# A change to a kernel

A Trainium2 kernel in Tile for eight cores. Each change is traced through the code before it is run; then its result is given, and at the end why.

## The inputs

From the reference program:

~~~python
D_MODEL = 1024
BATCH = 1
SEQ = 2048
DEPTH = 1
S5_WIDTH = D_MODEL
S5_GROUP = 16
S5_GROUPS = S5_WIDTH // S5_GROUP
S5_STATE = 64
SSD_HEAD_DIM = 64
SSD_WIDTH = D_MODEL
SSD_HEADS = SSD_WIDTH // SSD_HEAD_DIM
SSD_GROUPS = 2
SSD_STATE = 128
SSD_CONV = 4
SSD_CHUNK = 128
SSD_CONV_DIM = SSD_WIDTH + 2 * SSD_GROUPS * SSD_STATE
MIX_WIDTH = S5_WIDTH + SSD_WIDTH
IN_PROJ = S5_WIDTH + SSD_WIDTH + SSD_CONV_DIM + SSD_HEADS
IN_SPLITS = (S5_WIDTH, S5_WIDTH + SSD_WIDTH, S5_WIDTH + SSD_WIDTH + SSD_CONV_DIM)
FFN_HIDDEN = ((8 * D_MODEL + 3 * 256 - 1) // (3 * 256)) * 256
EPS = 1e-6
kernel_name = 'hybrid_s5_ssd_parallel_heads'
_first_inputs = setup_float32
_narrow_inputs = setup_float32
~~~

## The kernel

This version passes the check below.

~~~python
import functools
import math
import numpy as np
import concourse.bass as bass
from concourse import mybir
from concourse.libnrt import PhysicalAddress, get_dma_mask_from_physical, logical_to_physical_core_id
from concourse.kernels.custom_comms.operand import DstId, remote_transfer
from concourse.kernels.custom_comms.mesh import (
    tile_mesh_allgather_device,
    tile_mesh_alltoall_device,
)
ACT = mybir.ActivationFunctionType
ALU = mybir.AluOpType
F32 = mybir.dt.float32
BF = mybir.dt.bfloat16
ALL = ("core_a", "core_b", "hbm")
GROUPS = [list(range(8))]
EPS = 1e-6
TWO_PI = 2.0 * math.pi
C1 = 6.28125
C2 = TWO_PI - C1
MAGIC = 12582912.0
PI_F = 3.1415925
TURN = 6.283185
NB4 = 19
def input_shard_spec():
    g = (None, ALL, None)
    return {
        "s5_lam_re": g,
        "s5_lam_im": g,
        "s5_log_step": (None, ALL),
        "s5_b_re": (None, ALL, None, None),
        "s5_b_im": (None, ALL, None, None),
        "s5_c_re": (None, ALL, None, None),
        "s5_c_im": (None, ALL, None, None),
        "s5_d": (None, ALL),
    }
def kernel(tc, ins, outs):
    nc = tc.nc
    import ml_dtypes
    out = outs[0]
    V, S, G, T = nc.vector, nc.scalar, nc.gpsimd, nc.tensor
    ar = np.arange(128)
    ident_np = np.eye(128, dtype=np.float32)
    u_np = (ar[:, None] <= ar[None, :]).astype(np.float32)
    sl_np = (ar[:, None] > ar[None, :]).astype(np.float32)
    cbf = nc.inline_tensor(
        np.concatenate([ident_np, u_np, sl_np, np.ones((128, 128), np.float32)], axis=1).astype(ml_dtypes.bfloat16),
        name="const_bf",
    )
    kv = np.zeros((128, 17 + 16 + 128 + 66 + 66), np.float32)
    kv[:, 0:17] = np.arange(17)
    kv[:, 17:33] = 15 - np.arange(16)
    kv[:, 33:161] = np.arange(128)
    top = ar < 64
    o = 161
    for a, b, steps in ((0.25, 0.5, kv[0, 0:17]), (0.5, 0.75, kv[0, 0:17]), (0.25, 0.0, kv[0, 17:33]), (0.5, 0.25, kv[0, 17:33])):
        n = len(steps)
        kv[:, o : o + n] = steps
        kv[:, o + 66 : o + 66 + n] = np.where(top, a, b)[:, None]
        o += n
    cf = nc.inline_tensor(np.concatenate([kv, u_np, np.ones((128, 128), np.float32), sl_np], axis=1), name="const_f")
    NKV = kv.shape[1]
    pt = np.zeros((8, 16), np.float32)
    for r in range(8):
        pt[r, 0:8] = np.arange(8) < r
        pt[r, 8] = r > 0
    ptab = nc.inline_tensor(pt, name="pid_tab")
    pools = []
    order = tc.manual_schedule(engines={mybir.EngineType.PE, mybir.EngineType.Activation, mybir.EngineType.DVE, mybir.EngineType.Pool, mybir.EngineType.SP})
    order.__enter__()
    def sb(name, bufs=1):
        p = tc.sbuf_pool(name=name, bufs=bufs)
        pools.append(p)
        return p.__enter__()
    cst = sb("cst")
    wp = sb("wp", 6)
    act = sb("act")
    prm = sb("prm")
    ps = tc.psum_pool(name="ps", bufs=5)
    psp = ps.__enter__()
    pt_ = tc.psum_pool(name="pst", bufs=2)
    ptp = pt_.__enter__()
    pa_ = tc.psum_pool(name="psa", bufs=1)
    pap = pa_.__enter__()
    turn = [0, 0]
    def mm():
        turn[0] += 1
        return psp.tile([128, 512], F32, name="mm", tag=f"mm{turn[0] % 5}", bufs=1)
    def tp():
        turn[1] += 1
        return ptp.tile([128, 1024], BF, name="tp", tag=f"tp{turn[1] % 2}", bufs=1)
    def b4(name, shape=(128, 2, 1024), dt=BF):
        return act.tile(list(shape), dt, name=name, tag="b4", bufs=NB4)
    def c2(name, shape=(128, 1024), dt=BF):
        return act.tile(list(shape), dt, name=name, tag="c2", bufs=5)
    def k1(name):
        return act.tile([128, 256], F32, name=name, tag="k1", bufs=5)
    def take(gen, n):
        for _ in range(n):
            if next(gen, gen) is gen:
                return
    def drain(gen):
        for _ in gen:
            pass
    nhalf = cst.tile([128, 4], F32, name="nhalf")
    G.memset(nhalf[:], -0.5)
    ss = act.tile([128, 3], F32, name="ss")
    G.memset(ss[:], 0.0)
    warm = act.tile([128, 1], F32, name="warm")
    V.memset(warm[:], 0.0)
    hp = prm.tile([128, 1], F32, name="hp")
    V.memset(hp[:], math.pi / 2)
    S.activation(warm[:], warm[:], ACT.Exp)
    wz = act.tile([128, 512], BF, name="wz")
    V.memset(wz[:], 0.0)
    pz_ = mm()
    for _ in range(8):
        T.matmul(pz_[:], wz[:, 0:128], wz[:], start=True, stop=True)
    W3 = b4("W3", (128, 8, 256))
    V.memset(W3[:], 0.0)
    pid = nc.sync.partition_id()
    x = ins["x"]
    xr = b4("xr")
    for t in range(2):
        nc.sync.dma_start(out=xr[:, t, :], in_=x[0, bass.ds(pid * 256 + t * 128, 128), :])
    win = ins["w_in"][0].rearrange("(k p) n -> p k n", p=128)
    def wtile(src, cols, parts=1):
        t = wp.tile([128, 8, 512], BF, name="w")
        n = 8 // parts
        for i in range(parts):
            nc.sync.dma_start(out=t[:, i * n : i * n + n, 0:cols], in_=src[:, i * n : i * n + n, :])
        return t
    w_u = [wtile(win[:, :, 0:512], 512, 2)]
    xh = c2("xh", (3, 1024))
    nc.sync.dma_start(out=xh[:], in_=x[0, bass.ds((pid * 256 + 2045) % 2048, 3), :])
    ptb = cst.tile([128, 16], F32, name="ptb")
    nc.sync.dma_start(out=ptb[:], in_=ptab[bass.ds(pid, 1), :].to_broadcast([128, 16]))
    w_u.append(wtile(win[:, :, 512:1024], 512, 2))
    cfb = cst.tile([128, NKV + 384], F32, name="cfb")
    nc.gpsimd.dma_start(out=cfb[:, 0:NKV], in_=cf[:, 0:NKV])
    cb = cst.tile([128, 512], BF, name="cb")
    nc.scalar.dma_start(out=cb[:], in_=cbf[:, :])
    ident, umask, slow, ones = cb[:, 0:128], cb[:, 128:256], cb[:, 256:384], cb[:, 384:512]
    off = {"norm_mix": 0, "s5_lam_re": 8, "s5_lam_im": 16, "ssd_conv_w": 24, "ssd_conv_b": 72}
    offB = {"s5_norm": 0, "ssd_norm": 8, "norm_ffn": 16, "s5_b_glu": 24}
    vecN = act.tile([24, 128], BF, name="vecN")
    vecA = act.tile([60, 128], BF, name="vecA")
    vecB = act.tile([32, 128], BF, name="vecB")
    def rows(ap):
        return ap.rearrange("(r c) -> r c", c=128)
    nc.scalar.dma_start(out=vecN[0:8, :], in_=rows(ins["norm_mix"][0]))
    for nm in ("s5_lam_re", "s5_lam_im"):
        o = off[nm]
        nc.scalar.dma_start(out=vecN[o : o + 8, :].rearrange("r (d n) -> r d n", d=2), in_=ins[nm][0].unsqueeze(1).to_broadcast([8, 2, 64]))
    stb = prm.tile([128, 8], BF, name="stb")
    nc.gpsimd.dma_start(out=stb[:], in_=ins["s5_log_step"][:, :].to_broadcast([128, 8]))
    nc.gpsimd.dma_start(out=vecA[48:60, :], in_=rows(ins["ssd_conv_b"][0]))
    nc.gpsimd.dma_start(out=vecA[0:48, :], in_=rows(ins["ssd_conv_w"][0].rearrange("k c -> (k c)")))
    uf, onesf, slf = (cfb[:, NKV + 128 * i : NKV + 128 * i + 128] for i in range(3))
    rowb = cst.tile([1, 1568], BF, name="rowb")
    nc.gpsimd.dma_start(out=rowb[:, 1536:1552], in_=ins["ssd_dt_bias"][:, :])
    hb = cst.tile([128, 32], BF, name="hb")
    nc.gpsimd.dma_start(out=hb[:, 0:16], in_=ins["ssd_a_log"][:, :].to_broadcast([128, 16]))
    Bp = prm.tile([128, 2, 8, 16], BF, name="Bp")
    for i, nm in enumerate(("s5_b_re", "s5_b_im")):
        for d in range(2):
            nc.sync.dma_start(out=Bp[d * 64 : d * 64 + 64, i], in_=ins[nm][0].rearrange("g p h -> p g h"))
    Cn = prm.tile([128, 2, 128], BF, name="Cn")
    for i, nm in enumerate(("s5_c_re", "s5_c_im")):
        nc.sync.dma_start(out=Cn[:, i, :].rearrange("r (d n) -> r d n", d=2), in_=ins[nm][0].rearrange("g h p -> (g h) p").unsqueeze(1).to_broadcast([128, 2, 64]))
    wdt = cst.tile([128, 8, 16], BF, name="wdt")
    nc.sync.dma_start(out=wdt[:], in_=win[:, :, 3584:3600])
    w_x = [None] * 3
    for i in (2, 0):
        if i == 0:
            nc.sync.dma_start(out=cfb[:, NKV:], in_=cf[:, NKV:])
        w_x[i] = wtile(win[:, :, 2048 + i * 512 : 2048 + (i + 1) * 512], 512)
    dsk = prm.tile([16, 128], BF, name="dsk")
    nc.sync.dma_start(out=dsk[:], in_=ins["s5_d"][:, :].to_broadcast([16, 128]))
    nc.sync.dma_start(out=rowb[:, 0:1536], in_=ins["ssd_conv_b"][:, :])
    nc.sync.dma_start(out=hb[:, 16:32], in_=ins["ssd_d"][:, :].to_broadcast([128, 16]))
    gates = prm.tile([1, 8, 8], BF, name="gates")
    def gate(i, src):
        nc.sync.dma_start(out=gates[:, i, :], in_=src)
    junk = act.tile([128, 1024], BF, name="junk")
    step = prm.tile([128, 8], F32, name="step")
    for t in range(2):
        S.activation(junk[:], xr[:, t, :], ACT.Square, accum_out=ss[:, t : t + 1])
        if t == 0:
            S.activation(step[:], stb[:], ACT.Exp)
    rs = act.tile([128, 3], F32, name="rs")
    vt = cst.tile([128, 84], F32, name="vt")
    pv = tp()
    T.transpose(pv[:, 0:24], vecN[:], ident[0:24, 0:24])
    V.tensor_copy(out=vt[:, 0:24], in_=pv[:, 0:24])
    vt2 = cst.tile([128, 32], F32, name="vt2")
    def vcol(nm, i):
        return vt[:, off[nm] + i : off[nm] + i + 1] if nm in off else vt2[:, offB[nm] + i : offB[nm] + i + 1]
    xhn = c2("xhn", (3, 1024))
    xnT = b4("xnT", (128, 8, 260))
    xT = b4("xT", (128, 8, 256))
    xg = b4("xg", (128, 8, 256))
    rb = b4("rb", (128, 1024), F32)
    rsb = rb[:, 384:640]
    G.memset(rb[:, 0:128], 1.0)
    px = [tp(), tp()]
    for t in range(2):
        for k in range(8):
            o = (k % 4) * 256 + t * 128
            T.transpose(px[k // 4][:, o : o + 128], xr[:, t, k * 128 : (k + 1) * 128], ident)
    for _ in range(3):
        T.matmul(pz_[:], wz[:, 0:128], wz[:], start=True, stop=True)
    for k in range(4):
        V.tensor_scalar(xg[:, k, :], px[0][:, k * 256 : k * 256 + 256], vcol("norm_mix", k), None, ALU.mult)
        S.activation(xg[:, 4 + k, :], px[1][:, k * 256 : k * 256 + 256], ACT.Copy, scale=vcol("norm_mix", 4 + k))
    V.tensor_scalar(rs[:, 0:2], ss[:, 0:2], 1.0 / 1024, EPS, ALU.mult, ALU.add)
    G.tensor_tensor(rs[:, 0:2], rs[:, 0:2], nhalf[:, 0:2], ALU.pow)
    for i in range(2):
        V.tensor_copy(out=xT[:, i * 2 : i * 2 + 2, :].rearrange("p a b -> p (a b)"), in_=px[0][:, i * 512 : i * 512 + 512])
        S.copy(out=xT[:, 4 + i * 2 : 6 + i * 2, :].rearrange("p a b -> p (a b)"), in_=px[1][:, i * 512 : i * 512 + 512])
    for t in range(2):
        V.tensor_scalar(rb[:, 128 + t * 128 : 256 + t * 128], ident, rs[:, t : t + 1], None, ALU.mult)
    N = {}
    sph = c2("sph")
    cph = c2("cph")
    def s5_params():
        lr = vt[:, 8:16]
        li = vt[:, 16:24]
        e1 = prm.tile([128, 8], F32, name="e1")
        ang = prm.tile([128, 8], F32, name="ang")
        V.tensor_mul(ang[:], li, step[:])
        V.tensor_mul(e1[:], lr, step[:])
        mag = prm.tile([128, 8, 33], F32, name="mag")
        kvec = cfb[:, 0:33].unsqueeze(1).to_broadcast([128, 8, 33])
        V.tensor_tensor(mag[:], e1[:].unsqueeze(2).to_broadcast([128, 8, 33]), kvec, ALU.mult)
        yield
        S.activation(mag[:], mag[:], ACT.Exp)
        sm = prm.tile([128, 8], F32, name="sm")
        th = prm.tile([128, 8], F32, name="th")
        V.tensor_scalar(sm[:], ang[:], 1.0 / TWO_PI, MAGIC, ALU.mult, ALU.add)
        V.tensor_scalar(sm[:], sm[:], MAGIC, None, ALU.subtract)
        V.scalar_tensor_tensor(th[:], sm[:], -C1, ang[:], ALU.mult, ALU.add)
        yield
        V.scalar_tensor_tensor(th[:], sm[:], -C2, th[:], ALU.mult, ALU.add)
        V.tensor_scalar(th[:], th[:], PI_F, -PI_F, ALU.min, ALU.max)
        tht = prm.tile([128, 8], F32, name="tht")
        V.tensor_scalar(tht[:], th[:], 1.0 / TWO_PI, None, ALU.mult)
        args = prm.tile([128, 8, 66], F32, name="args")
        G.tensor_tensor(args[:], tht[:].unsqueeze(2).to_broadcast([128, 8, 66]), cfb[:, 161:227].unsqueeze(1).to_broadcast([128, 8, 66]), ALU.mult)
        G.tensor_tensor(args[:], args[:], cfb[:, 227:293].unsqueeze(1).to_broadcast([128, 8, 66]), ALU.add)
        yield
        t16 = prm.tile([128, 8], F32, name="t16")
        V.tensor_scalar(t16[:], tht[:], 16.0, None, ALU.mult)
        V.tensor_scalar(sm[:], t16[:], MAGIC, MAGIC, ALU.add, ALU.subtract)
        V.tensor_tensor(t16[:], t16[:], sm[:], ALU.subtract)
        phi = b4("phi", (128, 8, 128), F32)
        prn = b4("prn", (128, 1024), F32)
        pf = phi[:].rearrange("p g c -> p (g c)")
        G.tensor_tensor(phi[:], t16[:].unsqueeze(2).to_broadcast([128, 8, 128]), cfb[:, 33:161].unsqueeze(1).to_broadcast([128, 8, 128]), ALU.mult)
        yield
        af = args[:].rearrange("p a b -> p (a b)")
        rnd = b4("rnd", (128, 528), F32)
        V.tensor_scalar(rnd[:], af, MAGIC, MAGIC, ALU.add, ALU.subtract)
        V.tensor_tensor(af, af, rnd[:], ALU.subtract)
        sc = prm.tile([128, 16, 8], F32, name="sc")
        sn, cs, nr, q0 = (sc[:, i, :] for i in range(4))
        S.activation(warm[:], warm[:], ACT.Silu)
        S.activation(sn, th[:], ACT.Sin)
        S.activation(q0, th[:], ACT.Abs)
        S.activation(cs, q0, ACT.Sin, bias=hp[:], scale=-1.0)
        S.activation(af, af, ACT.Sin, scale=TURN)
        lam = vt[:, 8:24].rearrange("p (a g) -> p a g", a=2)
        den2, den, ee, pr, cc = (sc[:, 4:6, :], sc[:, 6, :], sc[:, 7:10, :], sc[:, 10:14, :], sc[:, 14:16, :])
        V.tensor_mul(den2, lam, lam)
        V.tensor_add(den, den2[:, 0], den2[:, 1])
        V.reciprocal(den, den)
        V.tensor_scalar(prn[:], pf, MAGIC, MAGIC, ALU.add, ALU.subtract)
        G.tensor_tensor(pf, pf, prn[:], ALU.subtract)
        yield
        m1 = mag[:, :, 1]
        V.tensor_tensor(nr, cs, m1, ALU.mult)
        V.tensor_tensor(ee[:, 1], sn, m1, ALU.mult)
        V.tensor_scalar(ee[:, 0:3:2], nr.unsqueeze(1).to_broadcast([128, 2, 8]), 1.0, None, ALU.subtract)
        V.tensor_tensor(pr[:, 0:2], ee[:, 0:2], lam, ALU.mult)
        V.tensor_tensor(pr[:, 2:4], ee[:, 1:3], lam, ALU.mult)
        V.tensor_tensor(cc[:, 0], pr[:, 0], pr[:, 1], ALU.add)
        V.tensor_tensor(cc[:, 1], pr[:, 2], pr[:, 3], ALU.subtract)
        V.tensor_tensor(cc, cc, den.unsqueeze(1).to_broadcast([128, 2, 8]), ALU.mult)
        yield
        S.activation(sph[:], pf, ACT.Sin, scale=TURN)
        S.activation(pf, pf, ACT.Abs)
        S.activation(cph[:], pf, ACT.Sin, bias=hp[:], scale=-TURN)
        yield
        PQ1 = args[:, :, 34:66]
        V.tensor_tensor(PQ1.rearrange("p g (a k) -> p g a k", a=2), PQ1.rearrange("p g (a k) -> p g a k", a=2), mag[:, :, 17:33].unsqueeze(2).to_broadcast([128, 8, 2, 16]), ALU.mult)
        H = prm.tile([128, 2, 8, 16], BF, name="H")
        hq = b4("hq", (128, 2, 8, 32), F32)
        for i in range(2):
            V.tensor_tensor(hq[:, i], PQ1, cc[:, i].unsqueeze(2).to_broadcast([128, 8, 32]), ALU.mult)
        V.tensor_tensor(H[:, 0], hq[:, 0, :, 0:16], hq[:, 1, :, 16:32], ALU.add)
        V.tensor_tensor(H[:, 1], hq[:, 0, :, 16:32], hq[:, 1, :, 0:16], ALU.subtract)
        yield
        PQ = prm.tile([128, 8, 34], BF, name="PQ")
        V.tensor_tensor(PQ[:].rearrange("p g (a k) -> p g a k", a=2), args[:, :, 0:34].rearrange("p g (a k) -> p g a k", a=2), mag[:, :, 0:17].unsqueeze(2).to_broadcast([128, 8, 2, 17]), ALU.mult)
        def cmul(dst, Xe, Ye, A, B, n, op, engs):
            t = b4("cm", (128, 8, n, 16))
            sh = [128, 8, n, 16]
            engs[0].tensor_tensor(dst[:], Xe.unsqueeze(3).to_broadcast(sh), A.unsqueeze(2).to_broadcast(sh), ALU.mult)
            engs[1].tensor_tensor(t[:], Ye.unsqueeze(3).to_broadcast(sh), B.unsqueeze(2).to_broadcast(sh), ALU.mult)
            yield
            V.tensor_tensor(dst[:], dst[:], t[:], op)
            yield
        W1t = N["W1t"] = b4("W1t", (128, 8, 16, 16))
        W2a = N["W2a"] = b4("W2a", (128, 8, 17, 16))
        W2b = N["W2b"] = b4("W2b", (128, 8, 16, 16))
        m16 = N["m16"] = b4("m16", (128, 8, 128), F32)
        Pe, Qe = PQ[:, :, 0:17], PQ[:, :, 17:34]
        N["w2a"] = cmul(W2a, Pe, Qe, Cp[:, 0], Cp[:, 1], 17, ALU.add, (G, G))
        N["w2b"] = cmul(W2b, Qe[:, :, 1:17], Pe[:, :, 1:17], Cp[:, 0], Cp[:, 1], 16, ALU.subtract, (G, V))
        yield from cmul(W1t, H[:, 0], H[:, 1], Bp[:, 0], Bp[:, 1], 16, ALU.add, (V, G))
        S.copy(m16[:], mag[:, :, 16:17].to_broadcast([128, 8, 128]))
        V.memset(m16[:, :, 0:1], 0.0)
        yield
    sp = s5_params()
    diag = act.tile([128, 12, 4, 128], BF, name="diag", tag="s16", bufs=2)
    wcv = vt[:, 24:72].rearrange("p (k j) -> p j k", j=12)
    def tap(j, eng=G):
        if eng is G:
            G.tensor_tensor(diag[:, j], ident.unsqueeze(1).to_broadcast([128, 4, 128]), wcv[:, j].unsqueeze(2).to_broadcast([128, 4, 128]), ALU.mult)
        else:
            for k in range(4):
                S.activation(diag[:, j, k], ident, ACT.Copy, scale=wcv[:, j, k : k + 1])
    uT = b4("uT", (128, 8, 256))
    pu = [mm() for _ in range(4)]
    def u_first(ks):
        for k in ks:
            for j in range(4):
                T.matmul(pu[j][:, 0:256], w_u[0][:, k, j * 128 : (j + 1) * 128], xg[:, k, :], start=k == 0, stop=k == 7)
    def normed(ks):
        for k in ks:
            V.scalar_tensor_tensor(xnT[:, k, 4:260], xT[:, k, :], vcol("norm_mix", k), rsb, ALU.mult, ALU.mult)
    u_first(range(4))
    pv = tp()
    T.transpose(pv[:, 0:60], vecA[:], ident[0:60, 0:60])
    u_first(range(4, 6))
    pr = pap.tile([128, 512], F32, name="acc")
    T.matmul(pr[:, 0:256], rb[:, 0:128], rb[:, 128:384], start=True, stop=True)
    u_first(range(6, 8))
    take(sp, 4)
    S.copy(rsb, pr[:, 0:256])
    S.copy(out=vt[:, 24:84], in_=pv[:, 0:60])
    S.activation(junk[0:3, :], xh[:], ACT.Square, accum_out=ss[0:3, 2:3])
    V.tensor_scalar(rs[0:3, 2:3], ss[0:3, 2:3], 1.0 / 1024, EPS, ALU.mult, ALU.add)
    G.tensor_tensor(rs[0:3, 2:3], rs[0:3, 2:3], nhalf[0:3, 0:1], ALU.pow)
    for j in (8, 9, 10):
        tap(j, S)
    for j in (11, 0, 1):
        tap(j)
    normed(range(1))
    def uevac(j, p):
        V.tensor_tensor(uT[:, j, :], p[:, 0:256], rsb, ALU.mult)
    for j in range(4):
        uevac(j, pu[j])
    V.tensor_scalar(xhn[:], xh[:], rs[0:3, 2:3], ptb[0:3, 8:9], ALU.mult, ALU.mult)
    normed(range(1, 8))
    for j in range(4, 8):
        p = mm()
        for k in range(8):
            T.matmul(p[:, 0:256], w_u[1][:, k, (j - 4) * 128 : (j - 3) * 128], xg[:, k, :], start=k == 0, stop=k == 7)
        uevac(j, p)
    uAll = b4("uAll", (128, 8, 256))
    tile_mesh_alltoall_device(tc, uAll[:], uT[:], replica_groups=GROUPS, stream="u")
    gate(0, uAll[0:1, 7, 0:8])
    w_x[1] = wtile(win[:, :, 2048 + 512 : 2048 + 1024], 512)
    w_z = [wtile(win[:, :, 1024 + i * 512 : 1024 + (i + 1) * 512], 512) for i in range(2)]
    for nm, o in offB.items():
        nc.sync.dma_start(out=vecB[o : o + 8, :], in_=rows(ins[nm][0]))
    gfin = cst.tile([128, 1024], BF, name="gfin")
    nc.sync.dma_start(out=gfin[:], in_=ins["norm_final"][:].unsqueeze(0).to_broadcast([128, 1024]))
    wglu = ins["s5_w_glu"][0].rearrange("(k p) n -> p k n", p=128)
    wout = ins["w_out"][0].rearrange("(k p) n -> p k n", p=128)
    w_g = [wtile(wglu[:, :, i * 512 : (i + 1) * 512], 512) for i in range(2)]
    w_ob = [wtile(wout[:, 8:16, i * 512 : (i + 1) * 512], 512) for i in range(2)]
    dtp = act.tile([128, 2, 16], F32, name="dtp")
    dta = act.tile([128, 3, 16], F32, name="dta")
    dtb = act.tile([128, 2, 16], BF, name="dtb")
    dhi = act.tile([128, 2, 16], BF, name="dhi")
    edec = act.tile([128, 112], F32, name="edec")
    wx = act.tile([128, 3, 16], BF, name="wx")
    et0 = act.tile([128, 16], BF, name="et0")
    U16 = mybir.dt.uint16
    PAY = 144
    snd = c2("snd", (128, 8, PAY), U16)
    rcv = c2("rcv", (128, 8, PAY), U16)
    seg = [b4("seg", (128, 16, 128)) for _ in range(2)]
    def decays():
        S.activation(dtp[:].rearrange("p a b -> p (a b)"), pd[:, 0:32], ACT.Softplus)
        ahb = act.tile([128, 16], F32, name="ahb")
        S.activation(ahb[:], hb[:, 0:16], ACT.Exp)
        yield
        for t in range(2):
            V.scalar_tensor_tensor(dta[:, t, :], dtp[:, t, :], -1.0, ahb[:], ALU.mult, ALU.mult)
        V.tensor_copy(out=dhi[:], in_=dta[:, 0:2, :])
        V.tensor_copy(out=dta[:, 2, :], in_=dta[:, 0, :])
        V.tensor_copy(out=dtb[:], in_=dtp[:])
        for c in range(2):
            V.tensor_tensor(seg[c][:], umask.unsqueeze(1).to_broadcast([128, 16, 128]), dhi[:, c, :].unsqueeze(2).to_broadcast([128, 16, 128]), ALU.mult)
        yield
        pc = pap.tile([128, 512], F32, name="acc")
        df = dta[:].rearrange("p a b -> p (a b)")
        T.matmul(pc[:, 0:32], uf, df[:, 0:32], start=True, stop=True, skip_group_check=True)
        T.matmul(pc[:, 64:112], slf, df, start=True, stop=False, skip_group_check=True)
        T.matmul(pc[:, 64:80], onesf, df[:, 16:32], start=False, stop=True, skip_group_check=True)
        T.matmul(pc[:, 32:64], onesf, df[:, 0:32], start=True, stop=True, skip_group_check=True)
        S.activation(edec[:], pc[:, 0:112], ACT.Exp)
        V.tensor_mul(edec[:, 48:64], edec[:, 48:64], edec[:, 32:48])
        V.tensor_mul(wx[:, 0:2, :].rearrange("p a b -> p (a b)"), edec[:, 64:96], dtp[:].rearrange("p a b -> p (a b)"))
        V.tensor_mul(wx[:, 2, :], edec[:, 96:112], dtp[:, 0, :])
        V.tensor_copy(out=et0[:], in_=edec[:, 32:48])
        V.tensor_copy(
            out=snd[:, :, 128:PAY].bitcast(F32).rearrange("p (g s) h -> p g s h", g=2),
            in_=edec[:, 48:64].rearrange("p (g h) -> p g h", g=2).unsqueeze(2).to_broadcast([128, 2, 4, 8]),
        )
        yield
    L = [b4("L", (128, 16, 128)) for _ in range(2)]
    def seg_exp():
        for c in range(2):
            for q in range(4):
                p = mm()
                T.matmul(p[:], slow, seg[c][:, q * 4 : q * 4 + 4, :].rearrange("p a b -> p (a b)"), start=True, stop=True)
                S.activation(L[c][:, q * 4 : q * 4 + 4, :].rearrange("p a b -> p (a b)"), p[:], ACT.Exp)
                yield
    p = tp()
    for k in range(8):
        T.transpose(p[:, k * 4 : k * 4 + 3], xhn[:, k * 128 : (k + 1) * 128], ident[0:3, 0:3])
    V.tensor_tensor(xnT[:, :, 1:4], p[:, 0:32].rearrange("p (k c) -> p k c", c=4)[:, :, 0:3], vt[:, 0:8].unsqueeze(2).to_broadcast([128, 8, 3]), ALU.mult)
    take(sp, 2)
    pd = pap.tile([128, 512], F32, name="acc")
    for t in range(2):
        T.matmul(pd[:, t * 16 : t * 16 + 16], ones[0:1, :], rowb[:, 1536:1552], start=t == 0, stop=False, skip_group_check=True)
        for k in range(8):
            T.matmul(pd[:, t * 16 : t * 16 + 16], xnT[:, k, 4 + t * 128 : 132 + t * 128], wdt[:, k, :], start=False, stop=k == 7, skip_group_check=True)
    dc = decays()
    xbc = act.tile([128, 12, 260], BF, name="xbc", tag="b6", bufs=1)
    uc = b4("uc", (128, 8, 16, 16))
    uv = uAll[:].rearrange("p r (c s) -> p s (r c)", s=16)
    U = b4("U", (128, 2, 8, 128))
    def s5_in():
        for q in range(2):
            p = tp()
            for s in range(8):
                T.transpose(p[:, s * 128 : s * 128 + 128], uv[:, q * 8 + s, :], ident)
            V.tensor_copy(out=uc[:, :, q * 8 : q * 8 + 8, :].rearrange("p g s h -> p s g h"), in_=p[:].rearrange("p (s g h) -> p s g h", s=8, g=8))
            yield
        for hf in range(2):
            p = tp()
            for g in range(8):
                T.transpose(p[:, g * 128 : g * 128 + 128], uc[:, g, hf * 8 : hf * 8 + 8, :].rearrange("p s h -> p (s h)"), ident)
            S.copy(U[:, hf].rearrange("p g c -> p (g c)"), p[:])
            yield
    Cp = prm.tile([128, 2, 8, 16], BF, name="Cp")
    W1a = b4("W1a", (128, 2, 8, 128))
    W1b = b4("W1b", (128, 2, 8, 128))
    def w1_t():
        W1t = N["W1t"]
        for hf in range(2):
            p = tp()
            for g in range(8):
                T.transpose(p[:, g * 128 : g * 128 + 128], W1t[:, g, hf * 8 : hf * 8 + 8, :].rearrange("p s h -> p (s h)"), ident)
            pv2 = p[:].rearrange("p (g r) -> p g r", r=128)
            S.copy(W1a[:, hf], pv2)
            V.tensor_copy(out=W1b[:, hf, :, 0:64], in_=pv2[:, :, 64:128])
            S.mul(W1b[:, hf, :, 64:128], pv2[:, :, 0:64], -1.0)
            yield
    wt = w1_t()
    si = s5_in()
    sx = seg_exp()
    for n, j in enumerate((8, 9, 10, 11, 0, 1, 2, 3, 4, 5, 6, 7)):
        p = mm()
        for k in range(8):
            T.matmul(p[:, 0:259], w_x[j // 4][:, k, (j % 4) * 128 : (j % 4 + 1) * 128], xnT[:, k, 1:260], start=k == 0, stop=k == 7)
        if n == 0:
            p2 = tp()
            for i in range(2):
                T.transpose(p2[:, i * 128 : i * 128 + 128], Cn[:, i, :], ident)
            V.tensor_copy(out=Cp[:].rearrange("p a g h -> p (a g h)"), in_=p2[:, 0:256])
        S.copy(out=xbc[:, j, 0:259], in_=p[:, 0:259])
        if n == 0:
            take(sp, 2)
            for t in (2, 3):
                tap(t, S)
        if n in (0, 8):
            take(dc, 1)
        if n in (4, 5, 7, 8):
            take(si, 1)
        if n == 5:
            drain(sp)
            take(dc, 1)
            w2a, w2b = N["w2a"], N["w2b"]
            take(w2a, 1)
            for t in (4, 5, 6, 7):
                tap(t)
            take(w2b, 1)
        if n in (9, 10):
            take(wt, 1)
    W1t, W2a, W2b, m16 = (N[i] for i in ("W1t", "W2a", "W2b", "m16"))
    BC = c2("BC", (128, 4, 256))
    def conv_bc():
        for j in range(4):
            p = mm()
            for k in range(4):
                T.matmul(p[:, 0:256], diag[:, 8 + j, k, :], xbc[:, 8 + j, k : k + 256], start=k == 0, stop=k == 3)
            S.activation(BC[:, j, :], p[:, 0:256], ACT.Silu, bias=vcol("ssd_conv_b", 8 + j))
            yield
    wst = b4("wst", (128, 1024), F32)
    tmp = b4("tmp", (128, 1024), F32)
    pcs = b4("pcs", (128, 2, 8, 128))
    G.memset(pcs[:, :, :, 0:1], 0.0)
    def s5_states(q):
        cols = slice(q * 512, q * 512 + 512)
        pa, pb = mm(), mm()
        for w, pp in ((W1a, pa), (W1b, pb)):
            for g4 in range(4):
                g = q * 4 + g4
                for hf in range(2):
                    T.matmul(pp[:, g4 * 128 : g4 * 128 + 128], w[:, hf, g, :], U[:, hf, g, :], start=hf == 0, stop=hf == 1, skip_group_check=True)
        V.tensor_tensor(wst[:, cols], pa[:], cph[:, cols], ALU.mult)
        V.tensor_tensor(tmp[:, cols], pb[:], sph[:, cols], ALU.mult)
        V.tensor_tensor(wst[:, cols], wst[:, cols], tmp[:, cols], ALU.add)
        V.tensor_tensor_scan(wst[:, cols], m16[:].rearrange("p g c -> p (g c)")[:, cols], wst[:, cols], 0.0, ALU.mult, ALU.add)
    def s5_rotate(q):
        cols = slice(q * 512, q * 512 + 512)
        w3 = wst[:, cols].rearrange("p (g c) -> p g c", c=128)
        for i, tb in enumerate((cph, sph)):
            V.tensor_tensor(pcs[:, i, q * 4 : q * 4 + 4, 1:128], w3[:, :, 0:127], tb[:, cols].rearrange("p (g c) -> p g c", c=128)[:, :, 0:127], ALU.mult)
    def hsplit(ap):
        return ap.rearrange("q (h p) -> q p h", p=64)
    def hv(ap):
        return ap.rearrange("q (g p h) -> q g p h", g=2, h=8)
    def hbc(ap):
        return ap.rearrange("q (g h) -> q g h", g=2).unsqueeze(2).to_broadcast([128, 2, 64, 8])
    def ph(ap):
        return ap.rearrange("q (p h) -> q p h", h=8)
    xs = b4("xs")
    def conv_x():
        for c in range(2):
            for h in range(2):
                p = mm()
                T.matmul(p[:], ones[0:1, :], rowb[:, h * 512 : h * 512 + 512], start=True, stop=False, skip_group_check=True)
                for i in range(4):
                    for k in range(4):
                        T.matmul(
                            p[:, i * 128 : (i + 1) * 128],
                            xbc[:, h * 4 + i, c * 128 + k : c * 128 + k + 128],
                            diag[:, h * 4 + i, k, :],
                            start=False,
                            stop=(i == 3 and k == 3),
                            skip_group_check=True,
                        )
                S.activation(ph(xs[:, c, h * 512 : h * 512 + 512]), hsplit(p[:]), ACT.Silu)
                yield
    dskd = prm.tile([16, 8, 16], F32, name="dskd")
    V.tensor_tensor(dskd[:], dsk[:].rearrange("p (g h) -> p g h", h=16), ident[0:16, 0:16].unsqueeze(1).to_broadcast([16, 8, 16]), ALU.mult)
    Kt = b4("Kt", (16, 8, 256))
    zs = b4("zs")
    def zproj():
        for t in range(2):
            for h in range(2):
                p = mm()
                for k in range(8):
                    T.matmul(p[:], xnT[:, k, 4 + t * 128 : 132 + t * 128], w_z[h][:, k, :], start=k == 0, stop=k == 7)
                S.activation(zs[:, t, h * 512 : h * 512 + 512], p[:], ACT.Silu)
                yield
    zp = zproj()
    CBm = act.tile([128, 4, 128], BF, name="CBm")
    t1 = b4("t1")
    pcb = []
    def cb_mm():
        for c in range(2):
            p = tp()
            p = p[:].bitcast(F32)
            for g in range(2):
                T.matmul(p[:, g * 128 : g * 128 + 128], BC[:, g, c * 128 : c * 128 + 128], BC[:, 2 + g, c * 128 : c * 128 + 128], start=True, stop=True, skip_group_check=True)
            pcb.append(p)
    def cb_masked():
        for c in range(2):
            V.tensor_tensor(CBm[:, c * 2 : c * 2 + 2, :], pcb[c][:, 0:256].rearrange("p (g l) -> p g l", g=2), umask.unsqueeze(1).to_broadcast([128, 2, 128]), ALU.mult)
    def l_masked(c):
        for q in range(4):
            lq = L[c][:, q * 4 : q * 4 + 4, :]
            V.tensor_tensor(lq, lq, CBm[:, c * 2 + q // 2, :].unsqueeze(1).to_broadcast([128, 4, 128]), ALU.mult)
    def ssd_in():
        for c in range(2):
            for g in range(2):
                p = mm()
                for h in range(8):
                    T.matmul(p[:, h * 64 : h * 64 + 64], L[c][:, g * 8 + h, :], ph(xdt[:, c, g * 512 : g * 512 + 512])[:, :, h], start=True, stop=True, skip_group_check=True)
                V.tensor_tensor(hsplit(t1[:, c, g * 512 : g * 512 + 512]), hsplit(p[:]), ph(xsD[:, c, g * 512 : g * 512 + 512]), ALU.add)
            yield
    cx, cbc, w2a, w2b, zp, sd = conv_x(), conv_bc(), N["w2a"], N["w2b"], zproj(), ssd_in()
    drain(sx)
    S.activation(warm[:], warm[:], ACT.Silu)
    s5_states(0)
    drain(cbc)
    take(cx, 2)
    xw = b4("xw")
    xw2 = c2("xw2")
    xsD = b4("xsD")
    def weighted(c, g):
        cs_ = slice(g * 512, g * 512 + 512)
        V.tensor_tensor(ph(xw[:, c, cs_]), ph(xs[:, c, cs_]), wx[:, c, g * 8 : g * 8 + 8].unsqueeze(1).to_broadcast([128, 64, 8]), ALU.mult)
    def skipped(c):
        G.tensor_tensor(hv(xsD[:, c, :]), hv(xs[:, c, :]), hbc(hb[:, 16:32]), ALU.mult)
    drain(w2a)
    drain(w2b)
    weighted(0, 0)
    for gp in range(4):
        p = mm()
        for g2 in range(2):
            g = gp * 2 + g2
            T.matmul(p[0:16, g2 * 256 : g2 * 256 + 256], W1t[:, g, 15, :], W2a[:, g, 0:16, :].rearrange("p t h -> p (t h)"), start=True, stop=True, skip_group_check=True)
        pk = p[0:16, :].rearrange("p (g k) -> p g k", k=256)
        gs2 = slice(gp * 2, gp * 2 + 2)
        V.tensor_tensor(Kt[:, gs2, 0:16], pk[:, :, 0:16], dskd[:, gs2, :], ALU.add)
        S.copy(out=Kt[:, gs2, 16:256], in_=pk[:, :, 16:256])
    for s in range(8):
        nc.sync.dma_start(out=W3[s * 16 : s * 16 + 16, :, s * 16 : 256], in_=Kt[:, :, 0 : 256 - 16 * s])
    weighted(0, 1)
    s5_states(1)
    skipped(0)
    G.tensor_tensor(hv(xw2[:]), hv(xs[:, 0, :]), hbc(wx[:, 2, :]), ALU.mult)
    take(cx, 2)
    weighted(1, 0)
    s5_rotate(0)
    weighted(1, 1)
    s5_rotate(1)
    Brm = act.tile([128, 2, 256], BF, name="Brm")
    p = tp()
    for c in range(2):
        for g in range(2):
            T.transpose(p[:, (c * 2 + g) * 128 : (c * 2 + g + 1) * 128], BC[:, g, c * 128 : c * 128 + 128], ident)
    S.copy(Brm[:].rearrange("p a b -> p (a b)"), p[:, 0:512])
    take(zp, 1)
    cb_mm()
    for g in range(2):
        p = mm()
        for c in range(2):
            T.matmul(p[:], Brm[:, c, g * 128 : g * 128 + 128], xw[:, c, g * 512 : g * 512 + 512], start=c == 0, stop=c == 1)
        S.copy(snd[:, g * 4 : g * 4 + 4, 0:128].bitcast(BF), p[:].rearrange("p (s f) -> p s f", s=4))
    tile_mesh_alltoall_device(tc, rcv[:], snd[:], replica_groups=GROUPS, stream="s")
    skipped(1)
    cb_masked()
    xdt = b4("xdt")
    for c in range(2):
        V.tensor_tensor(hv(xdt[:, c, :]), hv(xs[:, c, :]), hbc(dtb[:, c, :]), ALU.mult)
    l_masked(0)
    l_masked(1)
    take(zp, 1)
    pvo = b4("pvo", (128, 8, 128))
    G.memset(pvo[:, 0, :], 0.0)
    G.tensor_copy(out=pvo[:, 1, :], in_=rcv[:, 0, 0:128].bitcast(BF))
    ef = b4("ef", (128, 7, 128), F32)
    for r in range(1, 7):
        e_in = ef[:, r - 1, :] if r > 1 else rcv[:, 0, 0:128].bitcast(BF)
        e_out = ef[:, r, :]
        V.tensor_tensor(e_out.rearrange("q (p h) -> q p h", h=8), e_in.rearrange("q (p h) -> q p h", h=8), rcv[:, r, 128:PAY].bitcast(F32).unsqueeze(1).to_broadcast([128, 16, 8]), ALU.mult)
        V.tensor_tensor(e_out, e_out, rcv[:, r, 0:128].bitcast(BF), ALU.add)
        G.tensor_copy(out=pvo[:, r + 1, :], in_=e_out)
    prev = b4("prev")
    tile_mesh_alltoall_device(tc, prev[:, 0, :].rearrange("p (s f) -> p s f", s=8), pvo[:], replica_groups=GROUPS, stream="s")
    gate(1, prev[0:1, 0, 0:8])
    w_oa = [wtile(wout[:, 0:8, i * 512 : (i + 1) * 512], 512) for i in range(2)]
    gs = b4("gs", (128, 16, 8, 16))
    gT = b4("gT", (128, 128, 16))
    gA = b4("gA", (128, 8, 256))
    for gp in range(4):
        p = mm()
        for g2 in range(2):
            g = gp * 2 + g2
            o = p[:, g2 * 256 : g2 * 256 + 256]
            T.matmul(o, pcs[:, 0, g, :], W2a[:, g, 1:17, :].rearrange("p t h -> p (t h)"), start=True, stop=False, skip_group_check=True)
            T.matmul(o, pcs[:, 1, g, :], W2b[:, g].rearrange("p t h -> p (t h)"), start=False, stop=False, skip_group_check=True)
            T.matmul(o, U[:, 0, g, :], W3[:, g, :], start=False, stop=False, skip_group_check=True)
            T.matmul(o[:, 128:256], U[:, 1, g, :], W3[:, g, 0:128], start=False, stop=True, skip_group_check=True)
        S.activation(
            gs[:, :, gp * 2 : gp * 2 + 2, :].rearrange("p t g h -> p g t h"),
            p[:].rearrange("p (g t h) -> p g t h", g=2, t=16),
            ACT.Gelu_apprx_tanh,
        )
    take(sd, 1)
    for q in range(2):
        p = tp()
        for t in range(8):
            T.transpose(p[:, t * 128 : t * 128 + 128], gs[:, q * 8 + t].rearrange("p g h -> p (g h)"), ident)
        S.copy(out=gT[:, :, q * 8 : q * 8 + 8].rearrange("p c t -> p t c"), in_=p[:].rearrange("p (t c) -> p t c", t=8))
    tile_mesh_alltoall_device(tc, gA[:], gT[:].rearrange("p (s c) t -> p s (c t)", s=8), replica_groups=GROUPS, stream="g")
    S0 = c2("S0")
    for g in range(2):
        p = mm()
        T.matmul(p[:], Brm[:, 0, g * 128 : g * 128 + 128], xw2[:, g * 512 : g * 512 + 512], start=True, stop=True)
        S.copy(S0[:, g * 512 : g * 512 + 512], p[:])
    drain(sd)
    pv = tp()
    T.transpose(pv[:, 0:32], vecB[:], ident[0:32, 0:32])
    V.tensor_copy(out=vt2[:], in_=pv[:, 0:32])
    hbg = act.tile([128, 8], F32, name="hbg")
    V.tensor_scalar(hbg[:], vt2[:, 24:32], 0.5, None, ALU.mult)
    take(zp, 1)
    V.tensor_tensor(hv(prev[:, 1, :]), hv(prev[:, 0, :]), hbc(et0[:]), ALU.mult)
    V.tensor_tensor(prev[:, 1, :], prev[:, 1, :], S0[:], ALU.add)
    yb = b4("yb")
    sy = act.tile([128, 2], F32, name="sy")
    def yoff(c):
        for g in range(2):
            cs_ = slice(g * 512, g * 512 + 512)
            p = mm()
            T.matmul(p[:], BC[:, 2 + g, c * 128 : c * 128 + 128], prev[:, c, cs_], start=True, stop=True)
            ev = edec[:, c * 16 + g * 8 : c * 16 + g * 8 + 8].unsqueeze(1).to_broadcast([128, 64, 8])
            V.tensor_tensor(hsplit(yb[:, c, cs_]), ph(p[:]), ev, ALU.mult)
        V.tensor_tensor(yb[:, c, :], yb[:, c, :], t1[:, c, :], ALU.add)
        V.tensor_tensor(yb[:, c, :], yb[:, c, :], zs[:, c, :], ALU.mult)
    ya = b4("ya", (128, 8, 256))
    sg = b4("sg", (128, 8, 256))
    qs = act.tile([128, 256], F32, name="qs")
    qsb = act.tile([128, 2, 256], BF, name="qsb")
    def summed(n, i, t):
        if n:
            G.tensor_tensor(qs[:] if n < 7 else qsb[:, i, :], qs[:], t, ALU.add)
    def glu(n):
        p = mm()
        for k in range(8):
            T.matmul(p[:, 0:256], w_g[n // 4][:, k, (n % 4) * 128 : (n % 4 + 1) * 128], gA[:, k, :], start=k == 0, stop=k == 7)
        S.activation(sg[:, n, :], p[:, 0:256], ACT.Tanh, bias=hbg[:, n : n + 1], scale=0.5)
        yield
        V.scalar_tensor_tensor(sg[:, n, :], sg[:, n, :], 1.0, gA[:, n, :], ALU.add, ALU.mult)
        V.tensor_scalar(ya[:, n, :], sg[:, n, :], vcol("s5_norm", n), None, ALU.mult)
        t_ = k1("qt") if n else qs
        G.tensor_tensor(t_[:], sg[:, n, :], sg[:, n, :], ALU.mult)
        summed(n, 0, t_[:])
        yield
    gl = [glu(n) for n in range(8)]
    yoff(0)
    drain(zp)
    yoff(1)
    def yb_norm(c):
        V.tensor_scalar(sy[:, c : c + 1], sy[:, c : c + 1], 1.0 / 1024, EPS, ALU.mult, ALU.add)
        G.tensor_tensor(sy[:, c : c + 1], sy[:, c : c + 1], nhalf[:, 0:1], ALU.pow)
        V.tensor_scalar(yb[:, c, :], yb[:, c, :], sy[:, c : c + 1], None, ALU.mult)
    S.activation(junk[:], yb[:, 0, :], ACT.Square, accum_out=sy[:, 0:1])
    take(gl[0], 1)
    take(gl[1], 1)
    S.activation(junk[:], yb[:, 1, :], ACT.Square, accum_out=sy[:, 1:2])
    yb_norm(0)
    take(gl[2], 1)
    take(gl[0], 1)
    yb_norm(1)
    take(gl[3], 1)
    take(gl[1], 1)
    take(gl[4], 1)
    take(gl[2], 1)
    take(gl[3], 1)
    take(gl[5], 1)
    ybT = b4("ybT", (128, 8, 256))
    for hf in range(2):
        p = tp()
        for kk in range(4):
            k = hf * 4 + kk
            for c in range(2):
                T.transpose(p[:, kk * 256 + c * 128 : kk * 256 + c * 128 + 128], yb[:, c, k * 128 : k * 128 + 128], ident)
        for kk in range(4):
            k = hf * 4 + kk
            if hf:
                V.tensor_scalar(ybT[:, k, :], p[:, kk * 256 : kk * 256 + 256], vcol("ssd_norm", k), None, ALU.mult)
            else:
                S.activation(ybT[:, k, :], p[:, kk * 256 : kk * 256 + 256], ACT.Copy, scale=vcol("ssd_norm", k))
    take(gl[6], 1)
    take(gl[7], 1)
    for n in range(4, 8):
        take(gl[n], 1)
    eps = act.tile([128, 2], F32, name="eps")
    V.memset(eps[:, 0:1], EPS)
    V.memset(eps[:, 1:2], 4.0 * EPS)
    def rstd_of(i, dst, e):
        pz = pap.tile([128, 512], F32, name="acc")
        T.matmul(pz[:, 0:256], ones, qsb[:, i, :], start=True, stop=True)
        S.activation(dst, pz[:, 0:256], ACT.Abs_reciprocal_sqrt, bias=eps[:, e : e + 1], scale=1.0 / 1024)
    xa = b4("xa", (128, 8, 256))
    def out_ssd(n):
        wc = slice((n % 4) * 128, (n % 4 + 1) * 128)
        p = mm()
        for i, k in enumerate((0, 4, 1, 5, 2, 6, 3, 7)):
            T.matmul(p[:, 0:256], w_ob[n // 4][:, k, wc], ybT[:, k, :], start=i == 0, stop=i == 7)
        V.tensor_tensor(xa[:, n, :], p[:, 0:256], xT[:, n, :], ALU.add)
    for n in range(8):
        out_ssd(n)
        if n == 5:
            S.activation(warm[:], warm[:], ACT.Abs_reciprocal_sqrt, bias=eps[:, 0:1])
    ra = k1("ra")
    rstd_of(0, ra[:], 1)
    x1 = b4("x1", (128, 8, 256))
    hU = b4("hU", (128, 8, 256))
    hT = b4("hT", (128, 8, 256))
    for n in range(8):
        wc = slice((n % 4) * 128, (n % 4 + 1) * 128)
        p = mm()
        for k in range(8):
            T.matmul(p[:, 0:256], w_oa[n // 4][:, k, wc], ya[:, k, :], start=k == 0, stop=k == 7)
        t_ = k1("xt")
        V.tensor_tensor(t_[:], p[:, 0:256], ra[:], ALU.mult)
        V.tensor_tensor(x1[:, n, :], t_[:], xa[:, n, :], ALU.add)
        V.tensor_scalar(hU[:, n, :], x1[:, n, :], vcol("norm_ffn", n), None, ALU.mult)
        t2 = k1("qt") if n else qs
        S.activation(t2[:], x1[:, n, :], ACT.Square)
        summed(n, 1, t2[:])
    rf = k1("rf")
    RAW = 5
    wgate = ins["w_gate"][0].rearrange("(k p) n -> p k n", p=128)
    wup = ins["w_up"][0].rearrange("(k p) n -> p k n", p=128)
    wdown = ins["w_down"][0].rearrange("(k p) n -> p k n", p=128)
    ff = act.tile([128, 22, 256], BF, name="ff", tag="s16", bufs=2)
    wd = []
    def load_down():
        a = len(wd)
        if a < 11:
            t = b4("wd")
            nc.sync.dma_start(out=t[:], in_=wdown[:, a * 2 : a * 2 + 2, :])
            wd.append(t)
    def gated(j, p, p2):
        gt = act.tile([128, 256], BF, name="gt", bufs=3)
        if j < RAW:
            gf = k1("gf")
            V.tensor_tensor(gf[:], p[:, 0:256], rf[:], ALU.mult)
            S.activation(gt[:], gf[:], ACT.Silu)
            gu = k1("gu")
            V.tensor_tensor(gu[:], p2[:, 0:256], rf[:], ALU.mult)
            V.tensor_tensor(ff[:, j, :], gu[:], gt[:], ALU.mult)
            if j < 4:
                for n in range(2 * j, 2 * j + 2):
                    V.tensor_tensor(hT[:, n, :], hU[:, n, :], rf[:], ALU.mult)
        else:
            S.activation(gt[:], p[:, 0:256], ACT.Silu)
            V.tensor_tensor(ff[:, j, :], p2[:, 0:256], gt[:], ALU.mult)
    for b in range(6):
        n4 = 4 if b < 5 else 2
        wg = wtile(wgate[:, :, b * 512 : b * 512 + n4 * 128], n4 * 128)
        wu = wtile(wup[:, :, b * 512 : b * 512 + n4 * 128], n4 * 128)
        if b >= 2:
            load_down()
            load_down()
            load_down()
        for i in range(n4):
            j = b * 4 + i
            h_ = hU if j < RAW else hT
            p, p2 = mm(), mm()
            for ks in ((range(8),) if j else (range(7), (7,))):
                for p_, w_ in ((p, wg), (p2, wu)):
                    for k in ks:
                        T.matmul(p_[:, 0:256], w_[:, k, i * 128 : i * 128 + 128], h_[:, k, :], start=k == 0, stop=k == 7)
                    if j == 1 and p_ is p:
                        rstd_of(1, rf[:], 0)
                        first()
            if j:
                gated(j, p, p2)
            else:
                first = functools.partial(gated, j, p, p2)
    fin = b4("fin")
    WAVES = ((1,), (2, 4), (5, 6), (3,), (7,))
    ev = [[wp.tile([128, 2, 1024], BF, name="w") for _ in WAVES] for _ in range(2)]
    def collect(t, src, ev):
        with tc.collective(replica_groups=GROUPS, shared_outs=[e[:] for e in ev], sems=len(WAVES), stream=("out", t)) as cc:
            recv = cc.sems
            for arm in tc.SwitchCoreId([mybir.EngineType.Pool, mybir.EngineType.SP], n=256):
                first = arm.logical - arm.logical % 8
                phys = [logical_to_physical_core_id(first + r, arm.node_id_4, trn_type="TRN2") for r in range(8)]
                masks = [get_dma_mask_from_physical(p, phys[0]) for p in phys]
                me = arm.logical % 8
                to = PhysicalAddress.from_phys(phys[0])
                if me:
                    mine = next(q for q, w in enumerate(WAVES) if me in w)
                    cc.remote_dma_fused(
                        [
                            remote_transfer(
                                dst_ids=[DstId(rid=to.rid, pnc=to.pnc)],
                                dma_engine_mask=masks[me],
                                remote_sem=recv[mine].sem,
                                src=src,
                                dst=ev[mine][:, WAVES[mine].index(me), :],
                            )
                        ]
                    )
                else:
                    o = out[0].rearrange("(r t p) d -> t p r d", r=8, t=2)[t]
                    nc.sync.dma_start(out=o[:, 0, :], in_=src)
                    cc.wait_entry_barrier(synchronizes=[])
                    for q, w in enumerate(WAVES):
                        a, b, n = w[0], w[-1], len(w)
                        cc.wait_inc(recv[q], sum(bin(masks[r]).count("1") for r in w), acquire=[ev[q][:]])
                        nc.sync.dma_start(out=o[:, a : b + 1 : max(1, b - a), :], in_=ev[q][:, 0:n, :])
    S.activation(warm[:], warm[:], ACT.Abs_reciprocal_sqrt, bias=eps[:, 0:1])
    sf = act.tile([128, 2], F32, name="sf")
    sfh = act.tile([128, 2, 2], F32, name="sfh")
    for t in range(2):
        pp = [mm(), mm()]
        fg = b4("fg", (128, 512), F32)
        for h in range(2):
            for i in range(4):
                T.matmul(pp[h][:, i * 128 : i * 128 + 128], x1[:, h * 4 + i, t * 128 : t * 128 + 128], ident, start=i == 0, stop=False, skip_group_check=True)
            for j in range(22):
                T.matmul(pp[h][:], ff[:, j, t * 128 : t * 128 + 128], wd[j // 2][:, j % 2, h * 512 : h * 512 + 512], start=False, stop=j == 21, skip_group_check=True)
            S.activation(junk[:, 0:512], pp[h][:], ACT.Square, accum_out=sfh[:, t, h : h + 1])
            if h == 0:
                V.tensor_tensor(fg[:], pp[0][:], gfin[:, 0:512], ALU.mult)
                V.tensor_scalar(sfh[:, t, 0:1], sfh[:, t, 0:1], 1.0 / 1024, EPS, ALU.mult, ALU.add)
        S.activation(sf[:, t : t + 1], sfh[:, t, 1:2], ACT.Abs_reciprocal_sqrt, bias=sfh[:, t, 0:1], scale=1.0 / 1024)
        S.activation(fin[:, t, 0:512], fg[:], ACT.Copy, scale=sf[:, t : t + 1])
        V.scalar_tensor_tensor(fin[:, t, 512:1024], pp[1][:], sf[:, t : t + 1], gfin[:, 512:1024], ALU.mult, ALU.mult)
        collect(t, fin[:, t, :], ev[t])
    order.__exit__(None, None, None)
    pa_.__exit__(None, None, None)
    pt_.__exit__(None, None, None)
    ps.__exit__(None, None, None)
    for p in reversed(pools):
        p.__exit__(None, None, None)
~~~

## The check

Each version is built for the chip and then run in the instruction-level simulator with its race detector on. The run must end, and the outputs must be finite and agree with the reference within bounds. A version can fail by a data race, a semaphore race, a deadlock, NaN or inf, wrong values, a read of memory that it has not written, or a refusal by the build. The simulator fills memory that was never written with NaN and refuses most reads of bytes that still belong to an earlier tile. Tile gives a tile its slot at its first write; tiles of one tag take their slots in the order in which the code first writes them, while other ready work may be reordered; a deadlock over slots is found when the kernel is built.

## Change 1, to the kernel above

~~~diff
--- before.py
+++ after.py
@@ -362,26 +362,15 @@
         V.tensor_tensor(uT[:, j, :], p[:, 0:256], rsb, ALU.mult)
     for j in range(4):
         uevac(j, pu[j])
+    normed(range(1, 5))
     V.tensor_scalar(xhn[:], xh[:], rs[0:3, 2:3], ptb[0:3, 8:9], ALU.mult, ALU.mult)
-    normed(range(1, 8))
+    normed(range(5, 8))
     for j in range(4, 8):
         p = mm()
         for k in range(8):
             T.matmul(p[:, 0:256], w_u[1][:, k, (j - 4) * 128 : (j - 3) * 128], xg[:, k, :], start=k == 0, stop=k == 7)
-        uevac(j, p)
+        pu.append(p)
     uAll = b4("uAll", (128, 8, 256))
-    tile_mesh_alltoall_device(tc, uAll[:], uT[:], replica_groups=GROUPS, stream="u")
-    gate(0, uAll[0:1, 7, 0:8])
-    w_x[1] = wtile(win[:, :, 2048 + 512 : 2048 + 1024], 512)
-    w_z = [wtile(win[:, :, 1024 + i * 512 : 1024 + (i + 1) * 512], 512) for i in range(2)]
-    for nm, o in offB.items():
-        nc.sync.dma_start(out=vecB[o : o + 8, :], in_=rows(ins[nm][0]))
-    gfin = cst.tile([128, 1024], BF, name="gfin")
-    nc.sync.dma_start(out=gfin[:], in_=ins["norm_final"][:].unsqueeze(0).to_broadcast([128, 1024]))
-    wglu = ins["s5_w_glu"][0].rearrange("(k p) n -> p k n", p=128)
-    wout = ins["w_out"][0].rearrange("(k p) n -> p k n", p=128)
-    w_g = [wtile(wglu[:, :, i * 512 : (i + 1) * 512], 512) for i in range(2)]
-    w_ob = [wtile(wout[:, 8:16, i * 512 : (i + 1) * 512], 512) for i in range(2)]
     dtp = act.tile([128, 2, 16], F32, name="dtp")
     dta = act.tile([128, 3, 16], F32, name="dta")
     dtb = act.tile([128, 2, 16], BF, name="dtb")
@@ -435,6 +424,20 @@
     for k in range(8):
         T.transpose(p[:, k * 4 : k * 4 + 3], xhn[:, k * 128 : (k + 1) * 128], ident[0:3, 0:3])
     V.tensor_tensor(xnT[:, :, 1:4], p[:, 0:32].rearrange("p (k c) -> p k c", c=4)[:, :, 0:3], vt[:, 0:8].unsqueeze(2).to_broadcast([128, 8, 3]), ALU.mult)
+    for j in range(4, 8):
+        uevac(j, pu[j])
+    tile_mesh_alltoall_device(tc, uAll[:], uT[:], replica_groups=GROUPS, stream="u")
+    gate(0, uAll[0:1, 7, 0:8])
+    w_x[1] = wtile(win[:, :, 2048 + 512 : 2048 + 1024], 512)
+    w_z = [wtile(win[:, :, 1024 + i * 512 : 1024 + (i + 1) * 512], 512) for i in range(2)]
+    for nm, o in offB.items():
+        nc.sync.dma_start(out=vecB[o : o + 8, :], in_=rows(ins[nm][0]))
+    gfin = cst.tile([128, 1024], BF, name="gfin")
+    nc.sync.dma_start(out=gfin[:], in_=ins["norm_final"][:].unsqueeze(0).to_broadcast([128, 1024]))
+    wglu = ins["s5_w_glu"][0].rearrange("(k p) n -> p k n", p=128)
+    wout = ins["w_out"][0].rearrange("(k p) n -> p k n", p=128)
+    w_g = [wtile(wglu[:, :, i * 512 : (i + 1) * 512], 512) for i in range(2)]
+    w_ob = [wtile(wout[:, 8:16, i * 512 : (i + 1) * 512], 512) for i in range(2)]
     take(sp, 2)
     pd = pap.tile([128, 512], F32, name="acc")
     for t in range(2):
@@ -457,7 +460,7 @@
             p = tp()
             for g in range(8):
                 T.transpose(p[:, g * 128 : g * 128 + 128], uc[:, g, hf * 8 : hf * 8 + 8, :].rearrange("p s h -> p (s h)"), ident)
-            S.copy(U[:, hf].rearrange("p g c -> p (g c)"), p[:])
+            (V.tensor_copy if hf else S.copy)(out=U[:, hf].rearrange("p g c -> p (g c)"), in_=p[:])
             yield
     Cp = prm.tile([128, 2, 8, 16], BF, name="Cp")
     W1a = b4("W1a", (128, 2, 8, 128))
@@ -469,7 +472,7 @@
             for g in range(8):
                 T.transpose(p[:, g * 128 : g * 128 + 128], W1t[:, g, hf * 8 : hf * 8 + 8, :].rearrange("p s h -> p (s h)"), ident)
             pv2 = p[:].rearrange("p (g r) -> p g r", r=128)
-            S.copy(W1a[:, hf], pv2)
+            (V.tensor_copy if hf else S.copy)(out=W1a[:, hf], in_=pv2)
             V.tensor_copy(out=W1b[:, hf, :, 0:64], in_=pv2[:, :, 64:128])
             S.mul(W1b[:, hf, :, 64:128], pv2[:, :, 0:64], -1.0)
             yield
@@ -485,11 +488,9 @@
             for i in range(2):
                 T.transpose(p2[:, i * 128 : i * 128 + 128], Cn[:, i, :], ident)
             V.tensor_copy(out=Cp[:].rearrange("p a g h -> p (a g h)"), in_=p2[:, 0:256])
-        S.copy(out=xbc[:, j, 0:259], in_=p[:, 0:259])
+        (V.tensor_copy if n < 6 else S.copy)(out=xbc[:, j, 0:259], in_=p[:, 0:259])
         if n == 0:
             take(sp, 2)
-            for t in (2, 3):
-                tap(t, S)
         if n in (0, 8):
             take(dc, 1)
         if n in (4, 5, 7, 8):
@@ -502,7 +503,9 @@
             for t in (4, 5, 6, 7):
                 tap(t)
             take(w2b, 1)
-        if n in (9, 10):
+        if n in (6, 7):
+            tap(n - 4, S)
+        if n in (8, 9):
             take(wt, 1)
     W1t, W2a, W2b, m16 = (N[i] for i in ("W1t", "W2a", "W2b", "m16"))
     BC = c2("BC", (128, 4, 256))
@@ -814,7 +817,7 @@
         S.activation(t2[:], x1[:, n, :], ACT.Square)
         summed(n, 1, t2[:])
     rf = k1("rf")
-    RAW = 5
+    RAW = 6
     wgate = ins["w_gate"][0].rearrange("(k p) n -> p k n", p=128)
     wup = ins["w_up"][0].rearrange("(k p) n -> p k n", p=128)
     wdown = ins["w_down"][0].rearrange("(k p) n -> p k n", p=128)
~~~

### Trace

1. The diff by hunk.
 - (a) `normed(range(1, 8))` is split around the `xhn` write, touching `xnT` and `xhn` on Vector.
 - (b) `uevac(j, p)` for j=4..7 becomes `pu.append(p)`, touching tags mm1..mm4.
 - (c) The `u` all-to-all, `gate(0, ...)`, `w_x[1]`, `w_z`, the `vecB` loads, `gfin`, `w_g` and `w_ob` move below the `xhn` transposes, after the delayed evacuations.
 - (d) The `U` and `W1a` copies go to Vector for hf=1.
 - (e) The `xbc` evacuation goes to Vector for n<6.
 - (f) Taps 2 and 3 move from n=0 to n=6 and 7.
 - (g) `take(wt, 1)` moves from n=9,10 to n=8,9.
 - (h) `RAW` goes from 5 to 6.

2. PSUM slots for (b). Could a later `mm()` take a bank whose `pu` tile is not yet evacuated? `turn[0]` gives `pz_` count 1, tag mm1. `pu[0..3]` take counts 2..5, tags mm2, mm3, mm4, mm0. The four new tiles take counts 6..9, tags mm1, mm2, mm3, mm4. mm1 was `pz_`, whose last use is the three warm-up matmuls earlier on PE. mm2..mm4 belonged to `pu[0..2]`, and `for j in range(4): uevac(j, pu[j])` stands before these matmuls. So all four can be live together. The next `mm()` is the first trip of the twelve-trip loop, count 10, tag mm0, last held by `pu[3]` and already evacuated. Count 11 takes mm1, which is `pu[4]`, evacuated at the new site before that loop. Between the old and new sites `decays` and `seg_exp` are only defined, so no `mm()` runs. The banks hold.

3. List indices. `pu.append(p)` runs for j=4..7 on a four-entry list, so `pu[4]..pu[7]` are the right tiles. `u_first` loops `range(4)` and has finished by then. The later `p = tp()` rebinds only the name `p`. Each evacuation still writes `uT[:, j, :]` with `rsb`.

4. Does anything recycle `rb` (which holds `rsb`) or `uT` before the delayed reads? The code between the old and new sites first-writes no `b4` tile: `uAll`, `seg` and `L` are only declared there, and `take(sp, 2)`, which first-writes `rnd` and `prn`, stands below the all-to-all in both versions. The `b4` first-write order (`uT`, `uAll`, `rnd`, `prn`, ...) is therefore unchanged, and every read of `rb` precedes the later first writes in program order. That closes it.

5. Vector against PE, for a cycle. Vector now does `normed(1..4)`, `xhn`, `normed(5..7)`, the halo multiply into `xnT[:, :, 1:4]`, then four evacuations. The halo multiply waits on PE's eight `xhn` transposes, which follow the 32 matmuls of j=4..7. Those matmuls need `xg`, `w_u[1]` and banks freed by evacuations that are earlier on Vector. The transposes use `tp()` count 5, tag tp1. Counts run: 1 `pv`, 2 and 3 `px`, 4 the `vecA` tile, 5 this one. tp1 was `px[1]`, read by Scalar's `xg` and `xT` copies much earlier. No edge points from an earlier instruction to a later one.

6. The all-to-all and the SP queue. `uT` is complete for j=0..7 before the call. Pool gets no instruction between the old and new positions. On SP, `gate(0, ...)` and the loads keep their relative order. In `wp`, six slots: `w_u` two, `w_x[2]`, `w_x[0]`, `w_x[1]`, `w_z[0]` fill them. `w_z[1]` waits for `w_u[0]`, `w_g[0]` for `w_u[1]`, `w_g[1]` for `w_x[2]` (last read at n=3), `w_ob[0]` for `w_x[0]` (n=7) and `w_ob[1]` for `w_x[1]` (n=11). No SP load behind these is needed by the loop, and `w_x[1]`, first read at n=8, is ahead of them. The names `gfin`, `wglu`, `wout`, `w_z`, `w_g` and `w_ob` are first read below their new place. No wait is lost.

7. Engine swaps (d) and (e). Each `tp` tile is [128, 1024] bf16, 2048 bytes, one bank. The Trainium skill's PSUM page lets VectorE read PSUM at any dtype, and the destinations are SBUF. `out=U[:, hf]...` and `p[:]` are both [128, 1024]; `W1a[:, hf]` and `pv2` are both [128, 8, 128]. `S.copy(out=..., in_=...)` already appears by keyword. Could `W1a` on Vector and `S.mul` on Scalar collide in one bank? Both read the same tile `p`, so Tile serialises the two engines' accesses to the bank, as it must for the existing `W1b` pair.

8. `xbc` on Vector, n=0..5. The written columns are 0:259, as before, and the widest conv read is k=3, c=1: 131..258, or `xbc[:, ., 3:259]`. Column 259 stays unread. At n=0 Vector does the `Cp` copy, the `xbc` copy, then the `sp` steps. `mm` tags rotate by five, and each reuse waits on a copy earlier in program order. Trip 5's copy precedes `drain(sp)`, and trip 11's is still on Scalar.

9. Taps (f). n=6 gives `tap(2, S)` and n=7 gives `tap(3, S)`, the same two indices. `diag[:, 2]` and `diag[:, 3]` are first read in `conv_x`, started with `take(cx, 2)` after the loop. Taps 4..7 at n=5 and 8..11, 0, 1 earlier complete all twelve. `wcv` comes from `vt[:, 24:84]`, written before the first tap. Nothing is read unwritten.

10. (g). `N["W1t"]` is filled by `drain(sp)` at n=5. At n=8 the order is `dc`, then `si`'s last transpose group, then `wt`'s first; at n=9 `wt`'s second. `tp` rotation order and the `b4` order `U`, `W1a`, `W1b` are as before, since the `dc` stage at n=8 writes no `b4` tile.

11. `RAW = 6`. For j=5, `h_` is `hU`, so p and p2 are unscaled and `gated` multiplies both by `rf`: consistent. `hT` is filled for n=0..7 by j=0..3, before its first use at j=6. `hU` lives until j=5 (b=1); `load_down` starts at b=2, so its `b4` slots are not asked for sooner. `k1` gains one `gf`/`gu` pair with `rf` held as it already is across j=0..4; each pair's readers follow at once.

12. Every suspicion closed. The riskiest new access is the delayed `uevac(4..7)`, holding mm1..mm4 across the transposes. The line that closes it is the first post-change `mm()` at count 10, which lands on mm0, with the evacuations written before it. The forecast is that the version passes.

Verdict before the run: it passes the check (chance of passing: 90 in 100).

### Result

The version passed the check.

## Why change 1 passed

A near version deadlocked:

~~~text
concourse.bass_interp.DeadlockException: Deadlock detected!
Tile w_439 (needed by I-440, InstDMACopy from kernel.py::132) is waiting for a slot of tag 'w' (without tag= or offset=, a tile's tag is its name) of pool 'wp' (bufs=6); all of that tag's slots are held by w_386, w_388, w_396, w_398, w_400, w_402.
If the tiles on a line above must be live at the same time, raise bufs= for their tag or give some of them another tag.
Core 0, ins I-653, InstMatmult from kernel.py::485 deadlocked waiting for instruction I-440, InstDMACopy from kernel.py::132 to complete in instruction I-653
[cut]
~~~

From that version to this one:

~~~diff
--- before.py
+++ after.py
@@ -372,13 +372,4 @@
         pu.append(p)
     uAll = b4("uAll", (128, 8, 256))
-    w_z = [wtile(win[:, :, 1024 + i * 512 : 1024 + (i + 1) * 512], 512) for i in range(2)]
-    for nm, o in offB.items():
-        nc.sync.dma_start(out=vecB[o : o + 8, :], in_=rows(ins[nm][0]))
-    gfin = cst.tile([128, 1024], BF, name="gfin")
-    nc.sync.dma_start(out=gfin[:], in_=ins["norm_final"][:].unsqueeze(0).to_broadcast([128, 1024]))
-    wglu = ins["s5_w_glu"][0].rearrange("(k p) n -> p k n", p=128)
-    wout = ins["w_out"][0].rearrange("(k p) n -> p k n", p=128)
-    w_g = [wtile(wglu[:, :, i * 512 : (i + 1) * 512], 512) for i in range(2)]
-    w_ob = [wtile(wout[:, 8:16, i * 512 : (i + 1) * 512], 512) for i in range(2)]
     dtp = act.tile([128, 2, 16], F32, name="dtp")
     dta = act.tile([128, 3, 16], F32, name="dta")
@@ -439,4 +430,13 @@
     gate(0, uAll[0:1, 7, 0:8])
     w_x[1] = wtile(win[:, :, 2048 + 512 : 2048 + 1024], 512)
+    w_z = [wtile(win[:, :, 1024 + i * 512 : 1024 + (i + 1) * 512], 512) for i in range(2)]
+    for nm, o in offB.items():
+        nc.sync.dma_start(out=vecB[o : o + 8, :], in_=rows(ins[nm][0]))
+    gfin = cst.tile([128, 1024], BF, name="gfin")
+    nc.sync.dma_start(out=gfin[:], in_=ins["norm_final"][:].unsqueeze(0).to_broadcast([128, 1024]))
+    wglu = ins["s5_w_glu"][0].rearrange("(k p) n -> p k n", p=128)
+    wout = ins["w_out"][0].rearrange("(k p) n -> p k n", p=128)
+    w_g = [wtile(wglu[:, :, i * 512 : (i + 1) * 512], 512) for i in range(2)]
+    w_ob = [wtile(wout[:, 8:16, i * 512 : (i + 1) * 512], 512) for i in range(2)]
     take(sp, 2)
     pd = pap.tile([128, 512], F32, name="acc")
~~~

The place where it could break most easily is pool `wp`, with six slots under tag `w` and tiles first written in code order. After the change that order is `w_u[0]`, `w_u[1]`, `w_x[2]`, `w_x[0]`, `w_x[1]`, `w_z[0]`. Then `w_z[1]` takes the slot of `w_u[0]`, `w_g[0]` that of `w_u[1]`, `w_g[1]` that of `w_x[2]` (last read at n=3), `w_ob[0]` that of `w_x[0]` (n=7) and `w_ob[1]` that of `w_x[1]` (n=11). None of those readers needs a later tile. The line that keeps this is `w_x[1] = wtile(...)` standing before `w_z`, `w_g` and `w_ob`.

The near version loads those six before `w_x[1]`. They end up in all six slots, matching the six holders in the message, likely two each of `w_z`, `w_g` and `w_ob`. `w_439`, likely `w_x[1]`, then waits for a slot whose readers come after the twelve-trip loop: `w_z` is read in `zproj`, `w_g` in `glu`, `w_ob` in `out_ssd`. I-653, an `InstMatmult` that needs that load, likely trip n=8, stops the PE ahead of all of them.

The rule comes from the message and the stated slot behaviour: a tile waits until a holder of its tag is released.

The trace in hindsight. Step 6 decided it: its slot sequence recounts correctly, including the releases at n=3, 7 and 11, and it puts `w_x[1]`, first read at n=8, ahead of the loads that wait. Step 2's tags recount too: `pu[4..7]` are counts 6 to 9 on mm1 to mm4, and count 10 lands on mm0. The pass settles, for the simulator, the doubts over the late evacuations, the `tp` and `b4` orders and `RAW = 6`. No step rests on left-out lines. Only the chip side stays not run.

To carry over. When weight loads that share a slot-limited tag are moved, list the tiles in first-write order against `bufs` and check that each wait for a slot is released by readers that come before the waiting tile's own first reader on an in-order engine.
